# A change to a kernel

A Trainium2 kernel in raw Bass. Each change is traced through the code before it is run; then its result is given, and at the end why.

## The inputs

From the reference program:

~~~python
D_MODEL = 2048
BATCH = 1
SEQ = 256
DEPTH = 1
N_BRANCHES = 3
POOL_WINDOWS = (2, 4, 8, 16)
N_POOL_GROUPS = 4
POOL_DIM = D_MODEL // 2
POOL_GROUP_DIM = POOL_DIM // N_POOL_GROUPS
CONV_DIM = D_MODEL // 2
CONV_WIDTH = 3
N_HEADS = 8
HEAD_DIM = 128
N_KV_HEADS = 2
GROUP = N_HEADS // N_KV_HEADS
ATTN_DIM = N_HEADS * HEAD_DIM
IDX_HEADS = 16
IDX_DIM = 64
TOPK_MAX = 256
Q_BLOCK = 128
NUM_BUCKETS = 32
MAX_EXACT = NUM_BUCKETS // 2
MAX_DISTANCE = 128
BRANCH_DIM = D_MODEL // 2
MLP_HIDDEN = 4 * D_MODEL
NORM_EPS = 1e-6
IN_SPLITS = (POOL_DIM, CONV_DIM, CONV_DIM, CONV_DIM, ATTN_DIM, N_KV_HEADS * HEAD_DIM,
             N_KV_HEADS * HEAD_DIM, IDX_HEADS * IDX_DIM, IDX_DIM, IDX_HEADS)
IN_WIDTH = sum(IN_SPLITS)
CTX_LEN = 256
GRID_W = 64
ATT_W = (3 * D_MODEL) // 4
N_Q_HEADS = ATT_W // HEAD_DIM
N_KV_HEADS_2 = 4
Q_PER_KV = N_Q_HEADS // N_KV_HEADS_2
KV_W = N_KV_HEADS_2 * HEAD_DIM
FNET_W = D_MODEL // 4
N_FNET_GROUPS = 4
FNET_GROUP = FNET_W // N_FNET_GROUPS
def setup_inputs(seed=0):
    out = dict(first_inputs(seed))
    for name, value in second_inputs(seed + 1).items():
        if name != "x":
            out[name + "_2"] = value
    return out
def setup_inputs(seed=0):
    import zlib
    import numpy as np
    out = dict(_drawn_inputs(seed))
    spreads = {}
    factors = {'ctx_2': 5.758,
     'b_ada_2': 8.0,
     'norm_g_2': 8.0,
     'q_norm_g_2': 8.0,
     'k_norm_g_2': 8.0,
     'final_g_2': 5.563}
    for name, (base, spread) in spreads.items():
        noise = np.random.default_rng([zlib.crc32(name.encode()), seed]).standard_normal(out[name].shape)
        drawn = base * np.exp(spread * noise) if base else spread * noise
        out[name] = __import__('jax').numpy.asarray(drawn.astype(out[name].dtype))
    for name, factor in factors.items():
        out[name] = (out[name] * factor).astype(out[name].dtype)
    return out
~~~

## The kernel

This version passes the check below. Parts that the changes do not touch are left out, as marked.

~~~python
import math
from contextlib import ExitStack
import numpy as np
import concourse.bass as bass
from concourse import mybir
from concourse.alu_op_type import AluOpType as ALU
ACT = mybir.ActivationFunctionType
AX = mybir.AxisListType.X
F32 = mybir.dt.float32
F32R = mybir.dt.float32r
D = 2048
EPS = 1e-6
HID = 8192
KC = 2
NRAW = 5
# ... lines 16 to 18 left out
BIG = 1e30
PE, AC, DV, PO, SP = "pe", "act", "dve", "pool", "sp"
def constants():
# ... lines 22 to 35 left out
    cm = np.where(t[None, :] <= t[:, None], 0.0, -BIG)
    cm = cm.reshape(2, 128, 256).transpose(1, 0, 2).reshape(128, 512)
    inv = np.float32(10000.0) ** (-np.arange(32, dtype=np.float32) / np.float32(32))
    ang = np.stack([(t // 64).astype(np.float32)[:, None] * inv, (t % 64).astype(np.float32)[:, None] * inv], 1)
    co, si = np.cos(ang.astype(np.float64)), np.sin(ang.astype(np.float64))
    rc = np.tile(np.stack([co, co], 2).reshape(256, 128), (1, 4))
    rs = np.tile(np.stack([-si, si], 2).reshape(256, 128), (1, 4))
    rc = rc.reshape(2, 128, 512).transpose(1, 0, 2).reshape(128, 1024)
    rs = rs.reshape(2, 128, 512).transpose(1, 0, 2).reshape(128, 1024)
    a = 2 * np.pi * (np.outer(t, t) % 256) / 256
    cs = np.concatenate([np.cos(a), np.sin(a)], 1).reshape(2, 128, 512).transpose(1, 0, 2).reshape(128, 1024)
# ... lines 47 to 58 stand in the diff
class Program:
    def __init__(self, nc, ctx):
        self.nc, self.ctx = nc, ctx
        self.q = {e: [] for e in (PE, AC, DV, PO, SP)}
        self.seen = {e: {} for e in self.q}
# ... lines 64 to 67 left out
    def new_sem(self, name):
        self.sems[name] = self.ctx.enter_context(self.nc.semaphore("s_" + name))
        self.count[name] = 0
        return name
    def wait(self, eng, *tokens):
        for t in tokens:
            if t is None:
                continue
            if isinstance(t, list):
                self.wait(eng, *t)
                continue
            name, value = t
            if self.seen[eng].get(name, 0) < value:
                self.seen[eng][name] = value
                s = self.sems[name]
                self.q[eng].append(lambda e, s=s, v=value: e.wait_ge(s, v))
    def op(self, eng, fn, *tokens):
        self.wait(eng, *tokens)
        self.count[eng] += 1
        s = self.sems[eng]
        self.q[eng].append(lambda e: fn(e).then_inc(s, 1))
        return (eng, self.count[eng])
    def quiet(self, eng, fn, *tokens):
        self.wait(eng, *tokens)
        self.q[eng].append(fn)
    def dma(self, eng, sem, dst, src, *tokens):
        self.wait(eng, *tokens)
        self.count[sem] += 16
        s = self.sems[sem]
        self.q[eng].append(lambda e: e.dma_start(dst, src).then_inc(s, 16))
        return (sem, self.count[sem])
class Pool:
    def __init__(self, bufs):
        self.free = [(b, []) for b in bufs]
    def put(self, b, *tokens):
        self.free.append((b, list(tokens)))
class Operand:
    def __init__(self, hi, lo):
        self.hi, self.lo = hi, lo
        self.read = None
        self.ready = {}
class Job:
    def __init__(self, mode, op, w, kt0, nkt, cols, epilogue, need=(), gate=None):
        self.mode, self.op, self.w, self.kt0, self.nkt, self.cols = mode, op, w, kt0, nkt, cols
        self.epilogue, self.need = epilogue, need
        self.n = sum(c[1] for c in cols)
        self.banks = None
def program(nc, a, out, scratch_e, scratch_x):
    ctx = ExitStack()
    with ctx:
# ... lines 118 to 121 left out
        def at(name, shape, off, dt=F32):
            return nc.alloc_sbuf_tensor_at(name, shape, dt, offset=off)
        def sb(name, shape, dt=F32):
            size = 4 * int(np.prod(shape[1:]))
            t = at(name, shape, top[0], dt)
            top[0] += (size + 31) // 32 * 32
            return t
        raw = [sb(f"raw{i}", [128, KC, 512]) for i in range(NRAW)]
        whi = [sb(f"whi{i}", [128, KC, 512], F32R) for i in range(NSPL)]
        wlo = [sb(f"wlo{i}", [128, KC, 512], F32R) for i in range(NSPL)]
        op0_at = top[0]
        OP0 = Operand(sb("op0h", [128, 16, 256], F32R), sb("op0l", [128, 16, 256], F32R))
        op1_at = top[0]
        OP1 = Operand(sb("op1h", [128, 16, 256], F32R), sb("op1l", [128, 16, 256], F32R))
# ... lines 136 to 148 stand in the diff
        ss_all = sb("ss_all", [128, 3, 2, 4])
        big = top[0]
        assert big + 72 * 1024 <= nc.sbuf_usable_end, (big, nc.sbuf_usable_end)
        def bg(name, shape, kb, dt=F32):
            return at(name, shape, big + int(kb * 1024), dt)
# ... lines 154 to 156 left out
        v1 = bg("v1", [128, 2, 256], 11)
# ... lines 158 to 167 left out
        junk0 = bg("junk0", [128, 2048], 36)
        cz = bg("cz", [128, 4, 258], 44)
        gt = [bg(f"gt{i}", [128, 4, 256], 44 + 4 * i) for i in range(2)]
        x0 = bg("x0", [128, 2, 2048], 52)
        YA = Operand(bg("yah", [128, 8, 256], 52, F32R), bg("yal", [128, 8, 256], 60, F32R))
        cm = bg("cm", [128, 2, 256], 68)
        oneh = bg("oneh", [128, 384], 70)
        flip = bg("flip", [128, 128], 70)
        vst = bg("vst", [128, 128], 71.5)
        vsu = bg("vsu", [128, 128], 44)
        erow = bg("erow", [128, 384], 22)
        ktc = bg("ktc", [128, 4, 256], 0)
        vc = bg("vc", [128, 2, 512], 4)
# ... lines 181 to 190 stand in the diff
        vx = bg("vx", [128, 2, 512], 40)
        rct = bg("rct", [128, 2, 512], 44)
        rst = bg("rst", [128, 2, 512], 48)
        ub = bg("ub", [128, 2, 512], 52)
        cst = bg("cst", [128, 2, 512], 56)
        cdt = bg("cdt", [128, 2, 128], 60)
        MG = Operand(bg("mgh", [128, 16, 256], 24, F32R), bg("mgl", [128, 16, 256], 40, F32R))
# ... lines 198 to 203 left out
        bank = [ctx.enter_context(nc.psum_tensor(f"ps{i}", [128, 512], F32)) for i in range(8)]
        main = Pool([(bank[0], bank[1]), (bank[2], bank[3])])
        rows = Pool([0])
        misc = Pool([bank[4], bank[5], bank[6], bank[7]])
        raw_sem = [p.new_sem(f"raw{i}") for i in range(NRAW)]
        R = {}
        tasks = []
        statn = [0]
        def load(name, dst, src, *tokens, eng=PO):
            R[name] = p.dma(eng, p.new_sem("d_" + name), dst, src, *tokens)
            return R[name]
# ... lines 215 to 219 left out
        def dbg(name, ap, *toks):
            if DBG is not None:
                d = nc.dram_tensor("dbg_" + name, list(ap.shape), F32, kind="ExternalOutput").ap()
                p.dma(SP, p.new_sem("dbg_" + name), d, ap, *toks)
# ... lines 224 to 234 left out
        def until(cond, what=""):
            n = 0
            while not cond():
                step()
                n += 1
                assert n < 500, ("never ready", what)
            if n: UN.append((n, what))
        def start(gen):
            t = [gen, 0]
            try:
                n = next(gen)
                t[1] = (n or 1) - 1
                tasks.append(t)
            except StopIteration:
                pass
        def take(pool):
            while not pool.free:
                yield 1
            return pool.free.pop(0)
        def have(*names):
            while not all(n in R for n in names):
                yield 1
        def split(src, tok, hi, lo, *war, fast=False):
# ... lines 258 to 261 left out
            return p.op(DV, lambda e: e.tensor_tensor(lo, src, hi.bitcast(F32), ALU.subtract), t, tok, *war)
        def rstd(dst, ss, tok, n=D):
            t = p.op(DV, lambda e: e.tensor_scalar(dst, ss, 1.0 / n, EPS, ALU.mult, ALU.add), tok)
            k = dst.shape[-1]
            return p.op(PO, lambda e: e.tensor_tensor(dst, dst, mhalf[:, 0:k], ALU.pow), t, R["mhalf"])
        def norm_rows(src, dst, junk, tok, *war):
            done = []
# ... lines 269 to 275 stand in the diff
                done.append(p.op(DV, lambda e, tt=tt, s=s: e.tensor_scalar(dst[:, tt, :], src[:, tt, :], s[:, 1:2], None, ALU.mult), t, *war))
            return done
        def to_operand(src, toks, a_of, b_of, op, *war, last=None):
            for kp in range(8):
                ps, fr = yield from take(misc)
                for i in range(4):
                    kt, tt = 2 * kp + i // 2, i % 2
                    f = lambda e, kt=kt, tt=tt, i=i, ps=ps: e.transpose(
                        ps[:, i * 128:(i + 1) * 128], src[:, tt, kt * 128:(kt + 1) * 128], ident[:, :])
                    if i < 3:
                        p.quiet(PE, f, fr, toks, R["ident"])
                    else:
                        t = p.op(PE, f, fr, toks, R["ident"])
                tm, ftm = yield from take(tmp)
                for j in range(2):
                    kt = 2 * kp + j
                    b = 0.0 if b_of is None else b_of(kt)
                    u = p.op(AC, lambda e, j=j, kt=kt, ps=ps, tm=tm, b=b: e.activation(
                        tm[:, j * 256:(j + 1) * 256], ps[:, j * 256:(j + 1) * 256], ACT.Identity,
                        bias=b, scale=a_of(kt)), t, ftm)
                misc.put(ps, u)
                src2 = tm[:, :].rearrange("p (k t) -> p k t", k=2)
                z = split(src2, u, op.hi[:, 2 * kp:2 * kp + 2, :], op.lo[:, 2 * kp:2 * kp + 2, :], op.read, *war, fast=True)
                tmp.put(tm, z)
                op.ready[2 * kp] = op.ready[2 * kp + 1] = z
                if kp % 2:
                    yield 1
# ... lines 303 to 371 stand in the diff
            def run(job, t):
                nm = job.n // 128
                out_t = []
                for b in range((nm + 1) // 2):
                    k = min(2, nm - 2 * b)
                    o = dst[:, 2 * b:2 * b + k, :]
                    s = job.banks[b][:, 0:256 * k].rearrange("p (k t) -> p k t", k=k)
# ... lines 379 to 396 left out
        def ep_vw(job, t):
            o = []
            for tt in range(2):
                b = job.banks[tt]
                o.append(p.op(AC, lambda e, b=b, tt=tt: e.activation(v1[:, tt, :], b[:, 0:256], ACT.Copy), t))
                o.append(p.op(DV, lambda e, b=b, tt=tt: e.tensor_scalar(wi[:, tt, :], b[:, 256:272], 0.25, None, ALU.mult), o[-1]))
            R["v1"] = o
            done(job, o)
            start(indexer())
# ... lines 406 to 412 stand in the diff
            for tt, par, i in units:
                nh, nk = (2, 256) if tt else (4, 128)
                hs = [par + 2 * (nh * i + j) for j in range(nh)]
                ps, fr = yield from take(misc)
                for j, h in enumerate(hs):
                    lo = 64 * par
                    f = lambda e, j=j, h=h, ps=ps, lo=lo, tt=tt, nk=nk: e.matmul(
                        ps[:, j * nk:(j + 1) * nk], qb[lo:lo + 64, h // 2, tt * 128:tt * 128 + 128], kid[lo:lo + 64, 0:nk],
                        start=True, stop=True)
                    t = p.op(PE, f, fr, R["qi0"], R["qi1"], R["k1"])
                yield 1
                tm, ftm = yield from take(tmp)
                u = p.op(AC, lambda e, tm=tm, ps=ps: e.activation(tm[:, :], ps[:, :], ACT.Relu), t, ftm)
                misc.put(ps, u)
                for j, h in enumerate(hs):
# ... lines 428 to 434 stand in the diff
                tmp.put(tm, v)
                R["qi_read"] = t
                yield 1
            R["qi_done"] = t
            for tt in range(2):
                nk = 128 * (tt + 1)
                s, w, m = sc[:, tt, 0:nk], wk[:, tt, 0:nk], mk[:, tt, 0:nk]
# ... lines 442 to 453 left out
        def bias_table():
# ... lines 455 to 457 left out
            ps, fr = yield from take(misc)
# ... lines 459 to 465 left out
        def pool_ep(j):
            def run(job, t):
# ... lines 468 to 473 left out
                for g in range(2):
                    gg = 2 * j + g
                    ps, fr = yield from take(misc)
# ... lines 477 to 484 left out
                    tm, ftm = yield from take(tmp)
# ... lines 486 to 488 left out
                    ps, fr = yield from take(misc)
# ... lines 490 to 576 left out
        def attn1_table():
# ... lines 578 to 580 left out
            for i in range(4):
                tm, ftm = yield from take(tmp)
                load(f"bt{i}", tm[:, :].rearrange("p (h s) -> p h s", h=2), bass.AP(scratch_e.tensor, 768 * i, [[1, 128], [384, 2], [1, 256]]), R["erow_w"], ftm)
                ps, fr = yield from take(misc)
# ... lines 585 to 591 left out
        def attn1(hs):
            yield from have("mk", "q1", "q0", "x0T", "bt")
            for h in hs:
                ps, fr = yield from take(misc)
                g = h // 4
                for tt in range(2):
                    o = (0, 128, 384)
                    nk = 128 * (tt + 1)
# ... lines 600 to 603 left out
                tm, ftm = yield from take(tmp)
                st = col(8)
                r0 = []
                for tt in range(2):
                    nk = 128 * (tt + 1)
# ... lines 609 to 614 left out
                for tt in range(2):
                    nk = 128 * (tt + 1)
# ... lines 617 to 629 left out
                ps, fr = yield from take(misc)
# ... lines 631 to 639 left out
                ps, fr = yield from take(misc)
# ... lines 641 to 654 left out
        def gate_ep(n, c):
            def run(job, t):
                g = gt[(4 * n + c) % 2]
                fr = R.get(f"gtfree{(4 * n + c) % 2}")
                for m in range(4):
                    k = 64 + 16 * n + 4 * c + m
                    u = p.op(AC, lambda e, m=m, k=k: e.activation(
# ... lines 662 to 667 stand in the diff
            return run
        def branch_ep(n, c):
            def run(job, t):
                i = (4 * n + c) % 2
# ... lines 672 to 696 left out
        def wout_ep(c):
            def run(job, t):
# ... lines 699 to 702 left out
                for tt in range(2):
                    tm, ftm = yield from take(tmp)
# ... lines 705 to 707 left out
                    v = p.op(DV, lambda e, b=b, tt=tt: e.tensor_tensor(macc[:, tt, 512 * c:512 * c + 512], b[:, :], g1b[:, 512 * c:512 * c + 512], ALU.mult), u, R["g1b"])
# ... lines 709 to 714 left out
        def after_mix():
            ss = ss_t[0]
            xs = []
            for tt in range(2):
                s = col()
                t = p.op(DV, lambda e, tt=tt, s=s: e.tensor_reduce(s[:, 0:1], ss[:, tt, 0:4], AX, ALU.add), R["wout"])
                t = rstd(s[:, 1:2], s[:, 0:1], t)
# ... lines 722 to 735 stand in the diff
                    tm, ftm = yield from take(tmp)
                    k = 4 * c + 2 * b
                    bk = job.banks[b]
                    u = p.op(AC, lambda e, bk=bk, tm=tm: e.activation(tm[:, :], bk[:, :], ACT.Relu), t, ftm)
                    if b == 0:
                        u0 = u
                    v = p.op(DV, lambda e, tm=tm: e.tensor_tensor(tm[:, :], tm[:, :], tm[:, :], ALU.mult), u)
                    z = split(tm[:, :].rearrange("p (k t) -> p k t", k=2), v, OP1.hi[:, k:k + 2, :], OP1.lo[:, k:k + 2, :], OP1.read)
                    tmp.put(tm, z)
# ... lines 745 to 759 stand in the diff
                    if blk == 3:
                        tm, ftm = yield from take(tmp)
                        v = p.op(AC, lambda e, m=m, tt=tt, tm=tm: e.activation(tm[:, :], m, ACT.Square, accum_out=ss_t[1][:, tt, c:c + 1]), u, ftm)
                        tmp.put(tm, v)
# ... lines 764 to 791 stand in the diff
            def run(job, t):
                g = gqk[:, 0 if kind == "q" else 1, :]
                rope = kind != "kc"
                dst = {"q": qt, "k": ktx, "kc": ktc}[kind]
                fin, outs = [], []
                for tt in range(2):
                    b = job.banks[tt]
                    t1, f1 = yield from take(tmp)
                    s = col(8)
                    u = p.op(AC, lambda e, b=b, t1=t1: e.activation(t1[:, :], b[:, :], ACT.Square), t, f1)
                    v = p.op(DV, lambda e, t1=t1, s=s: e.tensor_reduce(s[:, 0:4], t1[:, :].rearrange("p (h d) -> p h d", h=4), AX, ALU.add), u)
                    v = rstd(s[:, 4:8], s[:, 0:4], v, 128)
                    for h in range(4):
                        w = p.op(DV, lambda e, h=h, b=b, t1=t1, s=s: e.scalar_tensor_tensor(
                            t1[:, 128 * h:128 * h + 128], b[:, 128 * h:128 * h + 128], s[:, 4 + h:5 + h], g, ALU.mult, ALU.mult), v, R["gq"], R["gk"])
                    fin.append(w)
                    if rope:
                        t2, f2 = yield from take(tmp)
                        sv = t1[:, :].rearrange("p (a h f) -> p a h f", h=2, f=32)
                        dv = t2[:, :].rearrange("p (a h f) -> p a h f", h=2, f=32)
                        rv = rst[:, tt, :].rearrange("p (a h f) -> p a h f", h=2, f=32)
                        y1 = p.op(DV, lambda e, sv=sv, dv=dv, rv=rv: e.tensor_tensor(dv[:, :, 0, :], sv[:, :, 1, :], rv[:, :, 0, :], ALU.mult), w, f2, R["rope"])
                        y2 = p.op(DV, lambda e, sv=sv, dv=dv, rv=rv: e.tensor_tensor(dv[:, :, 1, :], sv[:, :, 0, :], rv[:, :, 1, :], ALU.mult), w)
                        y3 = p.op(DV, lambda e, t1=t1, tt=tt: e.tensor_tensor(t1[:, :], t1[:, :], rct[:, tt, :], ALU.mult), y1, y2)
                        w = p.op(DV, lambda e, t1=t1, t2=t2: e.tensor_tensor(t1[:, :], t1[:, :], t2[:, :], ALU.add), y3)
                        tmp.put(t2, w)
                    outs.append((t1, w))
                done(job, fin)
                yield 3
                for tt in range(2):
                    t1, w = outs[tt]
                    ps, fr = yield from take(misc)
                    for h in range(4):
                        f = lambda e, h=h, ps=ps, t1=t1: e.transpose(ps[:, 128 * h:128 * h + 128], t1[:, 128 * h:128 * h + 128], ident[:, :])
                        u = p.op(PE, f, fr, w)
                    tmp.put(t1, u)
                    h0 = 4 * j
                    v = p.op(AC, lambda e, ps=ps, tt=tt, h0=h0: e.activation(
                        dst[:, h0:h0 + 4, 128 * tt:128 * tt + 128], ps[:, :].rearrange("p (h t) -> p h t", h=4), ACT.Copy), u, R.get("x2T"), R["branches"])
                    misc.put(ps, v)
                    if tt == 1:
                        R[f"{kind}t{j}"] = v
                    yield 1
            return run
        def v_ep(dst, name, *war):
            def run(job, t):
                o = []
                for tt in range(2):
                    b = job.banks[tt]
                    o.append(p.op(AC, lambda e, b=b, tt=tt: e.activation(dst[:, tt, :], b[:, :], ACT.Copy), t, [R[w] for w in war]))
                R[name] = o
                done(job, o)
                return
                yield
            return run
# ... lines 847 to 859 left out
        def fourier():
            yield from have("ub", "zb")
            for g in range(4):
                ps, fr = yield from take(misc)
# ... lines 864 to 867 left out
                tm, ftm = yield from take(tmp)
# ... lines 869 to 871 left out
                ps, fr = yield from take(misc)
# ... lines 873 to 877 left out
                tm, ftm = yield from take(tmp)
# ... lines 879 to 885 left out
        def attn2(hs):
            yield from have("kt0", "vx", "kct0", "vc")
            for h in hs:
# ... lines 889 to 891 left out
                for tt in range(2):
                    ps, fr = yield from take(misc)
# ... lines 894 to 928 left out
                ps, fr = yield from take(misc)
# ... lines 930 to 940 left out
                tm, ftm = yield from take(tmp)
# ... lines 942 to 992 left out
        def out2_ep(c):
            def run(job, t):
# ... lines 995 to 997 left out
                for tt in range(2):
                    tm, ftm = yield from take(tmp)
# ... lines 1000 to 1007 left out
                if c == 3:
                    outs = []
                    for tt in range(2):
# ... lines 1011 to 1013 left out
                        for hf in range(2):
# ... lines 1015 to 1017 left out
                            outs.append(p.dma(SP, p.new_sem(f"d_out{tt}{hf}"), out[0].rearrange("(t p) n -> p t n", p=128)[:, tt, sl], X2[:, tt, sl], t2))
                    p.wait(SP, *outs)
            return run
        ss_t = [ss_all[:, i, :, :] for i in range(3)]
        w_in, w_in2 = a["w_in"][0], a["w_in_2"][0]
        wbr, wg = a["w_branch"][0], a["w_gate"][0]
        p.new_sem("d_a5")
        jobs = []
# ... lines 1026 to 1034 stand in the diff
            return J("T", op, w, [(c0, n)], ep, **k)
        sideq = []
        def chunks(job):
            return [(job, k, min(KC, job.nkt - k)) for k in range(0, job.nkt, KC)]
        seq = []
        def add(*js):
            for j in js:
                seq.extend(chunks(j))
        def merge(main_jobs, side_jobs, every):
            m = [c for j in main_jobs for c in chunks(j)]
            s = [c for j in side_jobs for c in chunks(j)]
            for i, c in enumerate(m):
                seq.append(c)
# ... lines 1048 to 1054 stand in the diff
            J("W", OP0, w_in, [(5120, 256), (6656, 64), (6656, 64)], ep_kk),
            J("T", OP0, w_in, [(5376, 256), (6720, 16)], ep_vw),
            T(OP0, w_in, 0, pool_ep(0)),
            T(OP0, w_in, 512, pool_ep(1)),
        ]
        for blk in range(2):
            ph1 += [W(OP0, w_in, 1024 + 512 * blk, conv_u), W(OP0, w_in, 2048 + 512 * blk, conv_c(blk)),
                    W(OP0, w_in, 3072 + 512 * blk, conv_b(blk))]
        ph1 += [W(OP0, w_in, 4096, ev_copy(qb, "q0", "qi_done")), W(OP0, w_in, 4608, ev_copy(qb[:, 4:8, :], "q1", "qi_done"))]
        for n, op, k0 in ((0, OP1, 0), (1, OP1, 8), (2, YA, 0)):
# ... lines 1065 to 1079 stand in the diff
            W(OP0, w_in2, 2560, silu_ep(0, "za0")),
            T(OP0, w_in2, 512, qk_ep("q", 1)),
            T(OP0, w_in2, 4096, v_ep(ub, "ub", "x2T")),
            W(OP0, w_in2, 4608, silu_ep(12, "zb")),
            T(OP0, w_in2, 1024, qk_ep("q", 2)),
            W(OP0, w_in2, 3072, silu_ep(4, "za1")),
            W(OP0, w_in2, 3584, silu_ep(8, "za2")))
        def g2(c):
            return [W(OP0, w_in2, 5120 + 512 * c, gate2_ep(ga, c, "ga")),
                    W(OP0, w_in2, 7168 + 512 * c, gate2_ep(gb, c, "gb")),
                    W(OP1, a["w_proj_b_2"][0], 512 * c, pb_wait(c), nkt=4, kt0=12)]
        def pa(c):
            return [W(OP1, a["w_proj_a_2"][0], 512 * c, pa_wait(c), nkt=12, kt0=0)]
        add(*g2(0), *g2(1))
        merge(pa(0) + pa(1) + g2(2) + pa(2) + g2(3) + pa(3), [A(j) for j in range(8, 12)], 2)
        add(*[T(MG, a["w_out_2"][0], 512 * c, out2_ep(c)) for c in range(4)])
# ... lines 1096 to 1101 stand in the diff
        def late_loads():
            yield from have("x0T")
            load("pw", pw[:, :, :, :], a["pool_w"].rearrange("l g (c p) d -> p (l g) c d", p=128), R["x0T"])
            yield from have("branches")
            w = [R["branches"], R["attn1"]]
            load("xr", X[:, :, :], a["x"].rearrange("b (t p) n -> p (b t) n", p=128), *w)
            load("g1b", g1b[:, :], a["norm_gains"][0, 1:2, :].partition_broadcast(128).rearrange("p a n -> p (a n)"), *w)
# ... lines 1109 to 1122 left out
        def HCjobs_read():
            return HC.read if R.get("vc") else None
        if DBG is not None:
            start(dbg1())
        start(late_loads())
# ... lines 1128 to 1134 stand in the diff
        def emit_dma(i):
            job, k, nk = seq[i]
            w = [lo_tok[i - NRAW]] if i >= NRAW else []
            sl = i % NRAW
            o = 0
            for c0, cn in job.cols:
                t = p.dma(SP, raw_sem[sl], raw[sl][:, 0:nk, o:o + cn], job.w[:, k:k + nk, c0:c0 + cn], *w)
                o += cn
            return t
        dma_tok = {}
# ... lines 1145 to 1168 stand in the diff
            mms = []
            for kk in range(nk):
# ... lines 1171 to 1180 stand in the diff
                        mms.append((o, xh, h[:, kk, 0:job.n], kg == 0, False))
                        mms.append((o, xh, l[:, kk, 0:job.n], False, False))
                        mms.append((o, xl, h[:, kk, 0:job.n], False, end))
                else:
                    for m in range(job.n // 128):
                        o = job.banks[m // 2][:, 256 * (m % 2):256 * (m % 2) + 256]
                        wh, wl = (x[:, kk, 128 * m:128 * m + 128] for x in (h, l))
# ... lines 1188 to 1191 left out
            for q, (o, x, y, s, e_) in enumerate(mms):
# ... lines 1193 to 1195 left out
                else:
                    last = p.op(PE, f, w)
            job.wait0 = []
# ... lines 1199 to 1219 left out
        for e in (PE, AC, DV):
            p.wait(SP, (e, p.count[e]))
# ... lines 1222 to 1226 left out
        def _(eng):
            flush(eng, SP)
        @block.gpsimd
        def _(eng):
            flush(eng, PO)
        @block.scalar
        def _(eng):
            flush(eng, AC)
        @block.vector
        def _(eng):
            flush(eng, DV)
        @block.tensor
        def _(eng):
# ... lines 1240 to 1259 left out
~~~

## The check

Each version is built for the chip and then run in the instruction-level simulator with its race detector on. The run must end, and the outputs must be finite and agree with the reference within bounds. A version can fail by a data race, a semaphore race, a deadlock, NaN or inf, wrong values, a read of memory that it has not written, or a refusal by the build. The simulator fills memory that was never written with NaN and refuses most reads of bytes that still belong to an earlier tile.

## Change 1, to the kernel above

~~~diff
--- before.py
+++ after.py
@@ -47,12 +47,8 @@
     d = np.arange(128)
     b = 2 * np.pi * (np.outer(d, d) % 128) / 128
     cd = np.concatenate([np.cos(b), -np.sin(b)], 1) / math.sqrt(256 * 128)
-    s5 = np.zeros((5, 130), np.float32)
-    s5[:, 0] = (1, 0, 1, 0, 1)
-    s5[:, 1] = (0, 1, 0, 1, 1)
-    s5[:, 2:] = s5[:, 0:1]
     f = {"k_ident": np.eye(128), "k_flip": np.eye(128)[::-1], "k_pm": pm, "k_onehot": onehot, "k_cm": cm, "k_rc": rc, "k_rs": rs,
-         "k_cs": cs, "k_cd": cd, "k_s5": s5}
+         "k_cs": cs, "k_cd": cd}
     return {n: np.ascontiguousarray(v, dtype=np.float32) for n, v in f.items()}
 DBG = None
 UN = []
@@ -136,13 +132,12 @@
         tmp = Pool([sb(f"tmp{i}", [128, 512]) for i in range(6)])
         ident = sb("ident", [128, 128])
         vat = sb("vat", [128, 112])
-        vbt = sb("vbt", [128, 82])
-        c4 = sb("c4", [128, 188], F32R)
+        vbt = sb("vbt", [128, 114])
         csil = sb("csil", [128, 32])
         abt = sb("abt", [128, 32, 2])
         acol = sb("acol", [128, 16, 2])
         a5 = sb("a5", [128, 512])
-        s5 = sb("s5", [128, 130])
+        ones = sb("ones", [128, 128])
         gqk = sb("gqk", [128, 2, 128])
         mhalf = sb("mhalf", [128, 4])
         stat = sb("stat", [128, 420])
@@ -181,10 +176,9 @@
         X = bg("X", [128, 2, 2048], 8)
         macc = bg("macc", [128, 2, 2048], 24)
         HC = Operand(bg("hch", [128, 16, 256], 40, F32R), bg("hcl", [128, 16, 256], 56, F32R))
-        g1b = bg("g1b", [128, 2048], 40)
-        junk1 = bg("junk1", [128, 2048], 48)
-        g3b = at("g3b", [128, 2048], op1_at)
-        junk3 = at("junk3", [128, 2048], op1_at + 8192)
+        g1b = bg("g1b", [128, 2048], 0)
+        ctxs = at("ctxs", [128, 2, 2048], op0_at)
+        ctxj = at("ctxj", [128, 2048], op0_at + 16384)
         zs = bg("zs", [128, 16, 256], 8)
         qt = bg("qt", [128, 12, 256], 24)
         ktx = bg("ktx", [128, 4, 256], 36)
@@ -269,7 +263,7 @@
             sq = None
             for tt in range(2):
                 s = col()
-                t = sq = p.op(AC, lambda e, tt=tt, s=s: e.activation(junk, src[:, tt, :], ACT.Square, accum_out=s[:, 0:1]), tok[tt],
+                t = sq = p.op(AC, lambda e, tt=tt, s=s: e.activation(dst[:, tt, :] if junk is None else junk, src[:, tt, :], ACT.Square, accum_out=s[:, 0:1]), tok[tt],
                               *war, sq)
                 t = rstd(s[:, 1:2], s[:, 0:1], t)
                 yield 1
@@ -303,69 +297,74 @@
             if last:
                 R[last] = t
         R["mhalf"] = p.op(PO, lambda e: e.memset(mhalf[:, :], -0.5))
+        for tt in range(2):
+            load(f"x0{tt}", x0[:, tt, :], a["x"][0, 128 * tt:128 * tt + 128, :], eng=SP)
         load("va1", vst[0:64, :], a["norm_gains"].rearrange("l g (r c) -> (l g r) c", c=128), eng=SP)
         load("va2", vst[64:112, :], a["b_gate"].rearrange("l g (r c) -> (l g r) c", c=128), eng=SP)
         load("ident", ident[:, :], a["k_ident"], eng=SP)
-        load("s5", s5[0:5, :], a["k_s5"])
+        R["ones"] = p.op(PO, lambda e: e.memset(ones[:, :], 1.0))
         load("cm", cm[:, :, :], a["k_cm"].rearrange("p (t s) -> p t s", t=2))
         load("gq", gqk[:, 0, :], a["q_norm_g_2"].partition_broadcast(128).rearrange("p a n -> p (a n)"))
         load("gk", gqk[:, 1, :], a["k_norm_g_2"].partition_broadcast(128).rearrange("p a n -> p (a n)"))
         vec_rows = [("pool_scale", 8, "l (r c) -> (l r) c"), ("conv_w", 24, "l k (r c) -> (l k r) c"),
                     ("norm_g_2", 16, "l (r c) -> (l r) c"), ("q_norm_g_2", 1, None), ("k_norm_g_2", 1, None),
-                    ("c_2", 16, "l (r c) -> (l r) c"), ("c_ctx_2", 16, "(r c) -> r c")]
-        PS0, CW0, NG0, CC0 = 0, 8, 32, 50
+                    ("c_2", 16, "l (r c) -> (l r) c"), ("c_ctx_2", 16, "(r c) -> r c"), ("b_ada_2", 32, None)]
+        PS0, CW0, NG0, CC0, BA0 = 0, 8, 32, 50, 82
         r0 = 0
         for name, n, pat in vec_rows:
             src = a[name] if pat is None else a[name].rearrange(pat, c=128)
+            if name == "b_ada_2":
+                src = src[:, 0:4096].rearrange("l (r c) -> (l r) c", c=128)
             load("vb_" + name, vsu[r0:r0 + n, :], src, eng=SP)
             r0 += n
-        load("x0", x0[:, :, :], a["x"].rearrange("b (t p) n -> p (b t) n", p=128), eng=SP)
         def setup():
             ps, fr = yield from take(misc)
-            t = p.op(PE, lambda e: e.transpose(ps[:, 128:128 + 82], vsu[0:82, :], ident[0:82, 0:82]), R["ident"], *[R["vb_" + v[0]] for v in vec_rows])
-            R["vbt"] = p.op(DV, lambda e: e.tensor_copy(vbt[:, :], ps[:, 128:128 + 82]), t)
+            t = p.op(PE, lambda e: e.transpose(ps[:, 128:128 + 114], vsu[0:114, :], ident[0:114, 0:114]), R["ident"], *[R["vb_" + v[0]] for v in vec_rows])
+            R["vbt"] = p.op(DV, lambda e: e.tensor_copy(vbt[:, :], ps[:, 128:128 + 114]), t)
             t = p.op(PE, lambda e: e.transpose(ps[:, 0:112], vst[0:112, :], ident[0:112, 0:112]), R["va1"], R["va2"], R["vbt"])
             R["vat"] = p.op(DV, lambda e: e.tensor_copy(vat[:, :], ps[:, 0:112]), t)
             misc.put(ps, R["vat"])
-            z = p.op(DV, lambda e: e.memset(c4[:, :].bitcast(F32), 0.0))
             t = p.op(AC, lambda e: e.activation(csil[:, :], vbt[:, CC0:CC0 + 32], ACT.Sigmoid), R["vbt"])
-            t = p.op(DV, lambda e: e.tensor_tensor(csil[:, :], csil[:, :], vbt[:, CC0:CC0 + 32], ALU.mult), t)
-            cv = c4[:, 0:64].rearrange("p (k f) -> p f k", f=4)
-            sv = csil[:, :].rearrange("p (f k) -> p f k", f=2)
-            t = p.op(DV, lambda e: e.tensor_copy(cv[:, 0:2, :], sv), t, z)
-            R["c4"] = p.op(DV, lambda e: e.tensor_tensor(cv[:, 2:4, :], sv, cv[:, 0:2, :].bitcast(F32), ALU.subtract), t)
-            yield 3
-            xn = yield from norm_rows(x0, x0, junk0[:, :], [R["x0"]] * 2)
+            R["csil"] = p.op(DV, lambda e: e.tensor_tensor(csil[:, :], csil[:, :], vbt[:, CC0:CC0 + 32], ALU.mult), t)
+        def setup_x():
+            xn = yield from norm_rows(x0, x0, junk0[:, :], [R["x00"], R["x01"]])
+            yield from have("vat")
             yield from to_operand(x0, xn, lambda kt: vat[:, kt:kt + 1], None, OP0, R["vat"], last="x0T")
         def done(job, *tokens):
             main.put(job.banks, *tokens)
         def ada(j):
             def run(job, t):
-                b = job.banks
                 if j >= 8:
                     yield from have("attn2")
-                _, fa = yield from take(rows)
-                tb = p.dma(PO, "d_a5", a5[4:5, :], a["b_ada_2"][0:1, 512 * j:512 * j + 512], fa)
-                u = p.op(DV, lambda e: e.tensor_copy(a5[0:4, :], b[0:4, :]), t, fa)
-                misc.put(b, u)
+                    _, fa = yield from take(rows)
+                    tb = p.dma(PO, "d_a5", a5[0:1, :], a["b_ada_2"][0:1, 512 * j:512 * j + 512], fa)
                 yield 1
                 ps, fr = yield from take(misc)
+                acc = job.acc
                 if j < 8:
                     for m in range(4):
-                        f = lambda e, m=m, ps=ps: e.matmul(ps[:, 2 * m:2 * m + 2], a5[0:5, 128 * m:128 * m + 128], s5[0:5, 0:2], start=True, stop=True)
-                        t = p.op(PE, f, fr, u, tb, R["s5"])
-                    v = p.op(DV, lambda e: e.tensor_copy(abt[:, 4 * j:4 * j + 4, :], ps[:, 0:8].rearrange("p (m f) -> p m f", m=4)), t)
+                        for f_ in range(2):
+                            f = lambda e, m=m, f_=f_, ps=ps: e.matmul(ps[:, 2 * m + f_:2 * m + f_ + 1], acc[f_][:, 128 * m:128 * m + 128], ones[:, 0:1], start=True, stop=True)
+                            t = p.op(PE, f, fr, job.acc_tok, R["ones"])
+                    o = abt[:, 4 * j:4 * j + 4, :]
+                    w = p.op(DV, lambda e: e.tensor_copy(o, ps[:, 0:8].rearrange("p (m f) -> p m f", m=4)), t)
+                    for f_ in range(2):
+                        v = p.op(DV, lambda e, f_=f_: e.tensor_tensor(abt[:, 4 * j:4 * j + 4, f_], abt[:, 4 * j:4 * j + 4, f_], vbt[:, BA0 + 4 * j:BA0 + 4 * j + 4], ALU.add), w, R["vbt"])
                 else:
-                    t = p.op(PE, lambda e: e.matmul(ps[:, :], s5[0:5, 2:130], a5[0:5, :], start=True, stop=True), fr, u, tb, R["s5"])
+                    p.quiet(PE, lambda e: e.matmul(ps[:, :], ones[:, :], acc[0][:, :], start=True, stop=False), fr, job.acc_tok, R["ones"])
+                    t = p.op(PE, lambda e: e.matmul(ps[:, :], ones[0:1, :], a5[0:1, :], start=False, stop=True), tb)
                     o = gbc[:, 512 * (j - 8):512 * (j - 7)]
                     v = p.op(DV, lambda e: e.tensor_copy(o, ps[:, :]), t, R["attn2"])
-                rows.put(0, t)
+                    rows.put(0, t)
                 R[f"ada{j}"] = v
+                for x in acc:
+                    tmp.put(x, t)
                 misc.put(ps, v)
                 if j == 7:
+                    yield from have(*[f"ada{i}" for i in range(8)])
                     n = vbt[:, NG0:NG0 + 16]
                     for f in range(2):
-                        v = p.op(DV, lambda e, f=f: e.scalar_tensor_tensor(acol[:, :, f], abt[:, 16:32, f], 1.0, n, ALU.add, ALU.mult), v, R["vbt"])
+                        v = p.op(DV, lambda e, f=f: e.scalar_tensor_tensor(acol[:, :, f], abt[:, 16:32, f], 1.0, n, ALU.add, ALU.mult), v, R["vbt"], *[R[f"ada{i}"] for i in range(8)])
                     R["acol"] = v
             return run
         def ev_copy(dst, name, *war):
@@ -406,7 +405,7 @@
             return
             yield
         def indexer():
-            yield from have("qi0", "qi1", "k1", "v1", "cm")
+            yield from have("qi0", "qi1", "k1", "v1", "cm", "erow_w")
             first = [True, True]
             last = [None, None]
             units = [(1, par, i) for par in range(2) for i in range(4)] + [(0, par, i) for par in range(2) for i in range(2)]
@@ -428,7 +427,7 @@
                     s, r, w = sc[:, tt, 0:nk], tm[:, j * nk:(j + 1) * nk], wi[:, tt, h:h + 1]
                     if first[tt]:
                         first[tt] = False
-                        v = p.op(DV, lambda e, s=s, r=r, w=w: e.tensor_scalar(s, r, w, None, ALU.mult), u, R["v1"])
+                        v = p.op(DV, lambda e, s=s, r=r, w=w: e.tensor_scalar(s, r, w, None, ALU.mult), u, R["v1"], R["erow_w"])
                     else:
                         v = p.op(DV, lambda e, s=s, r=r, w=w: e.scalar_tensor_tensor(s, r, w, s, ALU.mult, ALU.add), u, last[tt])
                     last[tt] = v
@@ -662,6 +661,8 @@
                         g[:, m, :], job.banks[m // 2][:, 256 * (m % 2):256 * (m % 2) + 256], ACT.Sigmoid, bias=vat[:, k:k + 1]),
                         t, R["vat"], fr, R["cy1"])
                 gate_tok[n, c] = u
+                if (n, c) == (2, 3):
+                    R["gates_read"] = t
                 done(job, u)
                 return
                 yield
@@ -722,14 +723,15 @@
                 yield 1
                 xs.append(p.op(DV, lambda e, tt=tt, s=s: e.scalar_tensor_tensor(
                     X[:, tt, :], macc[:, tt, :], s[:, 1:2], X[:, tt, :], ALU.mult, ALU.add), t, R["xr"]))
-            xn = yield from norm_rows(X, macc, junk1[:, :], xs)
-            yield from to_operand(macc, xn, lambda kt: vat[:, 32 + kt:33 + kt], None, OP0, last="x1T")
-            ld = load("ctx", macc[:, :, :], a["ctx_2"].rearrange("b (t p) n -> p (b t) n", p=128), R["x1T"])
-            yield from have("acol")
-            cn = yield from norm_rows(macc, macc, a_junk(), [ld] * 2, R["acol"])
-            yield from to_operand(macc, cn, lambda kt: acol[:, kt, 1:2], lambda kt: abt[:, kt, 1:2], HC, R["acol"], R["x1T"], last="ctxT")
-        def a_junk():
-            return junk4[:, :]
+            xn = yield from norm_rows(X, macc, None, xs)
+            yield from to_operand(macc, xn, lambda kt: vat[:, 32 + kt:33 + kt], None, OP0, R["ctxT"], last="x1T")
+        def context():
+            yield from have("gates_read", "acol", "branches")
+            w = [R["gates_read"], R["attn1"], R["branches"]]
+            ld = load("ctx", ctxs[:, :, :], a["ctx_2"].rearrange("b (t p) n -> p (b t) n", p=128), *w)
+            yield 3
+            cn = yield from norm_rows(ctxs, ctxs, ctxj[:, :], [ld] * 2, R["acol"])
+            yield from to_operand(ctxs, cn, lambda kt: acol[:, kt, 1:2], lambda kt: abt[:, kt, 1:2], HC, R["acol"], *w, last="ctxT")
         def up_ep(blk, c):
             def run(job, t):
                 for b in range(2):
@@ -745,15 +747,24 @@
                     OP1.ready[k] = OP1.ready[k + 1] = z
                 done(job, u0, u)
             return run
+        gains = {}
+        def load_gain(c):
+            tm, ftm = yield from take(tmp)
+            src = a["norm_gains"][0, 3:4, 512 * c:512 * c + 512].partition_broadcast(128).rearrange("p a n -> p (a n)")
+            gains[c] = (tm, load(f"g3{c}", tm[:, :], src, ftm))
         def down_ep(blk, c):
             def run(job, t):
                 o = []
+                if blk == 3 or (blk, c) == (2, 3):
+                    n_ = c + 1 if blk == 3 else 0
+                    if n_ < 4:
+                        start(load_gain(n_))
                 for tt in range(2):
                     b = job.banks[tt]
                     m = macc[:, tt, 512 * c:512 * c + 512]
                     if blk == 0:
-                        yield from have("ctxT")
-                        u = p.op(AC, lambda e, b=b, m=m: e.activation(m, b[:, :], ACT.Copy), t, R["ctxT"])
+                        yield from have("x1T")
+                        u = p.op(AC, lambda e, b=b, m=m: e.activation(m, b[:, :], ACT.Copy), t, R["x1T"])
                     else:
                         u = p.op(DV, lambda e, b=b, m=m: e.tensor_tensor(m, b[:, :], m, ALU.add), t, R[f"mlp{c}"])
                     o.append(u)
@@ -764,28 +775,32 @@
                         R["ssq"] = v
                 R[f"mlp{c}"] = o
                 done(job, o)
+                if blk == 3:
+                    g, fg = gains.pop(c)
+                    for tt in range(2):
+                        m = macc[:, tt, 512 * c:512 * c + 512]
+                        v = p.op(DV, lambda e, m=m, g=g: e.tensor_tensor(m, m, g[:, :], ALU.mult), R["ssq"], fg)
+                    tmp.put(g, v)
+                    R["g3m"] = v
                 if (blk, c) == (3, 3):
                     start(after_mlp(o))
             return run
         def after_mlp(o):
             ss = ss_t[1]
-            load("g3b", g3b[:, :], a["norm_gains"][0, 3:4, :].partition_broadcast(128).rearrange("p a n -> p (a n)"), OP1.read)
             xs = []
             ts = []
             for tt in range(2):
                 s = col()
                 t = p.op(DV, lambda e, tt=tt, s=s: e.tensor_reduce(s[:, 0:1], ss[:, tt, 0:4], AX, ALU.add), R["ssq"], o)
                 ts.append((s, rstd(s[:, 1:2], s[:, 0:1], t)))
-            yield 3
+            yield 1
             for tt in range(2):
                 s, t = ts[tt]
-                t = p.op(DV, lambda e, tt=tt, s=s: e.scalar_tensor_tensor(
-                    macc[:, tt, :], macc[:, tt, :], s[:, 1:2], g3b[:, :], ALU.mult, ALU.mult), t, R["g3b"], R["mlp0"], R["mlp1"], R["mlp2"])
-                yield 1
-                xs.append(p.op(DV, lambda e, tt=tt: e.tensor_tensor(X[:, tt, :], X[:, tt, :], macc[:, tt, :], ALU.add), t))
+                xs.append(p.op(DV, lambda e, tt=tt, s=s: e.scalar_tensor_tensor(
+                    X[:, tt, :], macc[:, tt, :], s[:, 1:2], X[:, tt, :], ALU.mult, ALU.add), t, R["g3m"]))
                 yield 1
             R["xw"] = p.dma(PO, p.new_sem("d_xw"), scratch_x.rearrange("(t p) n -> p t n", p=128), X[:, :, :], *xs)
-            xn = yield from norm_rows(X, macc, junk3[:, :], xs)
+            xn = yield from norm_rows(X, macc, None, xs)
             R["x2n"] = xn
             yield from to_operand(macc, xn, lambda kt: acol[:, kt, 0:1], lambda kt: abt[:, kt, 0:1], OP0, R["acol"], last="x2T")
         def qk_ep(kind, j):
@@ -1026,9 +1041,10 @@
         def J(mode, op, w, cols, ep, nkt=16, kt0=0, wk0=0, need=()):
             wv = w.rearrange("(k p) n -> p k n", p=128)[:, wk0:wk0 + nkt, :]
             return Job(mode, op, wv, kt0, nkt, cols, ep, need)
-        C4 = Operand(c4, c4)
         def A(j):
-            return J("ada", C4, a["w_ada_2"][0], [(512 * j, 512)], ada(j), need=("c4",))
+            q = J("ada", Operand(None, None), a["w_ada_2"][0], [(512 * j, 512)], ada(j))
+            q.nv = 2 if j < 8 else 1
+            return q
         def W(op, w, c0, ep, **k):
             return J("W", op, w, [(c0, 512)], ep, **k)
         def T(op, w, c0, ep, n=512, **k):
@@ -1048,7 +1064,6 @@
                 if i % every == every - 1 and s:
                     seq.append(s.pop(0))
             seq.extend(s)
-        add(A(0), A(1))
         ph1 = [
             W(OP0, w_in, 5632, ev_copy(qb, "qi0", "x0T")),
             W(OP0, w_in, 6144, ev_copy(qb[:, 4:8, :], "qi1")),
@@ -1065,15 +1080,15 @@
             for c in range(4):
                 ph1 += [W(OP0, wg, 2048 * n + 512 * c, gate_ep(n, c)),
                         W(op, wbr[n], 512 * c, branch_ep(n, c), nkt=8, kt0=k0)]
-        merge(ph1, [A(j) for j in range(2, 6)], 7)
+        merge(ph1, [A(j) for j in range(8)], 3)
         add(*[T(OP1, a["w_out"][0], 512 * c, wout_ep(c)) for c in range(4)])
-        add(A(6), A(7))
+        add(T(HC, w_in2, 1536, qk_ep("kc", 0)))
         mid = []
         for blk in range(4):
             mid += [W(OP0, a["w_up"][0], 2048 * blk + 512 * c, up_ep(blk, c)) for c in range(4)]
             mid += [T(OP1, a["w_down"][0], 512 * c, down_ep(blk, c), wk0=16 * blk) for c in range(4)]
         add(*mid)
-        add(T(HC, w_in2, 1536, qk_ep("kc", 0)), T(HC, w_in2, 2048, v_ep(vc, "vc", "branches")))
+        add(T(HC, w_in2, 2048, v_ep(vc, "vc", "branches")))
         add(T(OP0, w_in2, 1536, qk_ep("k", 0)),
             T(OP0, w_in2, 2048, v_ep(vx, "vx", "x2T")),
             T(OP0, w_in2, 0, qk_ep("q", 0)),
@@ -1096,6 +1111,8 @@
         hooks = {}
         def at_job(job_name_chunk, fn):
             hooks.setdefault(job_name_chunk, []).append(fn)
+        start(context())
+        start(setup_x())
         start(setup())
         start(bias_table())
         load("pm", pm[:, :, :, :], a["k_pm"].rearrange("p (s g t) -> p s g t", s=2, g=4))
@@ -1128,7 +1145,6 @@
         start(attn1_table())
         start(attn1(range(0, 8, 2)))
         start(attn1(range(1, 8, 2)))
-        junk4 = bg("junk4", [128, 2048], 40)
         n = len(seq)
         lo_tok, pe_tok = {}, {}
         state = {"dma": 0, "split": 0}
@@ -1145,24 +1161,42 @@
         def emit_split(i):
             job, k, nk = seq[i]
             w = [pe_tok[i - NSPL]] if i >= NSPL else []
+            if job.mode == "ada":
+                if k == 0:
+                    until(lambda: len(tmp.free) >= job.nv and "csil" in R, "acc")
+                    got = [tmp.free.pop(0) for _ in range(job.nv)]
+                    job.acc, job.acc_tok = [g[0] for g in got], [[g[1], R["csil"]] for g in got]
+                for kk in range(nk):
+                    for f_ in range(job.nv):
+                        s_, c_, o_ = raw[i % NRAW][:, kk, :], csil[:, 16 * f_ + k + kk:16 * f_ + k + kk + 1], job.acc[f_]
+                        if k + kk == 0:
+                            f = lambda e, s_=s_, c_=c_, o_=o_: e.tensor_scalar(o_[:, :], s_, c_, None, ALU.mult)
+                        else:
+                            f = lambda e, s_=s_, c_=c_, o_=o_: e.scalar_tensor_tensor(o_[:, :], s_, c_, o_[:, :], ALU.mult, ALU.add)
+                        lo_tok[i] = job.acc_tok[f_] = p.op(DV, f, job.acc_tok[f_], dma_tok[i])
+                return
             r, h, l = raw[i % NRAW], whi[i % NSPL], wlo[i % NSPL]
             r, h, l = (x[:, 0:nk, 0:job.n] for x in (r, h, l))
             t = p.op(AC, lambda e: e.activation(h, r, ACT.Copy), dma_tok[i], *w)
             lo_tok[i] = p.op(DV, lambda e: e.tensor_tensor(l, r, h.bitcast(F32), ALU.subtract), t, dma_tok[i], *w)
         def emit_pe(i):
             job, k, nk = seq[i]
+            if job.mode == "ada":
+                pe_tok[i] = pe_tok.get(i - 1)
+                if k + nk == job.nkt:
+                    start(job.epilogue(job, None))
+                return
             if job.banks is None:
-                pool = misc if job.mode == "ada" else main
+                pool = main
                 until(lambda: pool.free, ("banks", i))
                 job.banks, job.fr = pool.free.pop(0)
                 for x in job.need:
                     until(lambda: x in R, x)
                 job.wait0 = [job.fr] + [R[x] for x in job.need]
             op = job.op
-            if job.mode != "ada":
-                for kk in range(k, k + nk):
-                    until(lambda: job.kt0 + kk in op.ready, ("operand", i, kk))
-                job.wait0 += [op.ready[job.kt0 + kk] for kk in range(k, k + nk)]
+            for kk in range(k, k + nk):
+                until(lambda: job.kt0 + kk in op.ready, ("operand", i, kk))
+            job.wait0 += [op.ready[job.kt0 + kk] for kk in range(k, k + nk)]
             w = job.wait0 + [lo_tok[i]]
             h, l = whi[i % NSPL], wlo[i % NSPL]
             last = None
@@ -1171,10 +1205,7 @@
                 kg = k + kk
                 ka = job.kt0 + kg
                 end = kg == job.nkt - 1
-                if job.mode == "ada":
-                    for m, ww in enumerate((h, l)):
-                        mms.append((job.banks[:, :], op.hi[:, 4 * ka:4 * ka + 128], ww[:, kk, 0:512], kg == 0 and m == 0, end and m == 1))
-                elif job.mode == "T":
+                if job.mode == "T":
                     for tt in range(2):
                         xh, xl = (x[:, ka, 128 * tt:128 * tt + 128] for x in (op.hi, op.lo))
                         o = job.banks[tt][:, 0:job.n]
~~~

### Trace

1. Hunks in order.
 - Constants: `k_s5` dropped.
 - Tiles: `vbt` 82 to 114 columns; `c4` and `s5` dropped; `ones` [128,128] added.
 - Overlays: `g1b` moves from 40 to 0 KiB; `junk1`, `g3b`, `junk3` and `junk4` go; `ctxs`/`ctxj` lie over OP0.
 - `norm_rows`: with `junk is None` the squares go to `dst`.
 - Setup: x0 is two DMAs, `b_ada_2` rows go into `vsu`, and `setup` splits into `setup` and `setup_x`.
 - `ada`: partial sums on DVE in `tmp` buffers, folded by matmuls against `ones`.
 - Indexer: waits for `erow_w`.
 - `gate_ep`: `gates_read`.
 - Context norm moves out of `after_mix`.
 - Down/after_mlp: gain held in a `tmp`, multiplied per column block.
 - Schedule: A(0..7) merged every 3, the kc job before `mid`.
 - `emit_split`/`emit_pe`: ada branch.

2. Tile space. `c4` (752, padded to 768) and `s5` (520, padded to 544) leave; `ones` adds 512 and `vbt` goes from 352 to 480. The net is 672 bytes less, so `big` moves down. `ctxs` is 16384 bytes, exactly `op0h`; `ctxj` is the first 8192 bytes of `op0l`.

3. Setup rows. 8+24+16+1+1+16+16 = 82 = BA0, and 82+32 = 114, matching the transpose of `vsu[0:114]` into columns 128..241 of one bank. `b_ada_2[:, 0:4096]` gives 32 rows. The transpose waits for every `vb_` load. `setup_x` uses `R["x00"]`, `R["x01"]`, created earlier, and waits `have("vat")` before evaluating `R["vat"]`.

4. Ada arithmetic, chunk k=0. `until(lambda: len(tmp.free) >= job.nv and "csil" in R` takes two buffers; the first product waits the buffer's free tokens, `csil` and `dma_tok[i]`. kk=1 accumulates, waiting the previous DVE token. Middle, k=8: `csil` columns 8, 9 and 24, 25. Last, k=14: columns 14, 15 and 30, 31. Row r of `vsu` holds elements 128r.., matching `(k p) n`, so column k multiplies the right weight rows.

5. Is a raw slot refilled too soon? `emit_dma` waits `lo_tok[i - NRAW]`, which for ada is the last DVE op of the chunk; the DVE queue is strict FIFO and the count reached covers the earlier ones. Each such op waited the slot's DMA count. For split slots, `pe_tok[i] = pe_tok.get(i - 1)` hands over a later PE token than the slot's last user. Closed.

6. Ada fold. j<8: `acc[f_][:, 128*m:...]` against `ones[:, 0:1]` gives [128,1], fp32 from SBUF into PSUM. Each matmul has `start=True`; the Trainium skill's PSUM page says this clears written bits over the bank but not data, and no group here accumulates, so the earlier columns stay. The copy waits the last; both adds wait `w`. The buffers return with the last PE token. j≥8: `start=True, stop=False` on `ones`, then a one-row matmul with `a5[0:1, :]` waiting `tb`; a5 reuse waits `fa`, which is that PE token. Both are consecutive on PE in their own bank.

7. Can the held accumulators starve `tmp`? There are six buffers. For j<8, two per job return shortly after the last chunk; a lookahead overlap holds four, leaving two. For j in 8..11 the epilogue waits `attn2` while holding one each, four at most; two remain for `attn2`, whose visible lines take one per head. No cycle appears.

8. `acol` needs all eight. Phase 1 has 14·8 + 12·8 + 12·4 = 256 chunks; 64 ada chunks, one per three, are placed by chunk 192. `have(*[f"ada{i}"...])` guards the dictionary reads.

9. Context. Does the load of `ctxs` overwrite OP0 under a reader? `gates_read` is the PE token of gate (2,3), the last OP0 reader of phase 1, and the DMA waits it. HC at 40..72 covers `gt`, YA and `cm`; its writes wait `*w`: branches, attn1 and gates_read. The inside of `branch_ep` is left out, but the same pair already protects the X load over phase-one storage.

10. Order after it. `to_operand` sets `R[last] = t`, the last transpose, so `ctxT` means `ctxs` has been read. The x1 writes into OP0 carry `R["ctxT"]`; `ctxj` was written by ScalarE before those transposes. Is `R["ctxT"]` present when `after_mix` evaluates it? The context needs about ten steps from `branches`, and four w_out jobs give 32 chunks first. `step` is left out; the margin is wide.

11. `g1b` at 0..8 against `ktc` at 0..4, since kc now directly follows w_out. The ScalarE write of `ktc` waits `u`, a transpose that waits `w`, a DVE token. `w` is emitted after the w_out multiplies that read `g1b`, as their epilogues start at least eight chunks earlier; the DVE count then covers those reads. `vc` comes after `mid`. HC remains intact through `mid`, since `junk1`, `junk4` and the old `g1b` are gone from 40..72.

12. `norm_rows(X, macc, None, xs)`: the square into `macc[:, tt]` waits `xs[tt]`, the DVE op that read it; the scaled write follows via `rstd`. `down_ep` block 0 overwrites macc after `x1T`, the last transpose of macc.

13. Gains. `load_gain(0)` starts at (2,3); `load_gain(c+1)` starts in epilogue (3,c), a job ahead of `gains.pop`. With a free buffer it finishes inside `start`. The multiply waits `R["ssq"]`, the ScalarE square of the second tt, which follows the first in FIFO order, and the DMA `fg`. `after_mlp` waits `g3m`, the last DVE multiply. Sum of squares before gain equals the old formula.

14. Operand readiness. OP0 is refilled for x1 and x2; the printed lines show no reset of `ready`, and the diff's visible part does not alter this.

15. Indexer: both first writes of `sc` wait `erow_w`, the drain of `erow`. `bias_table` needs nothing from the indexer in its visible lines.

16. Weighing. No race, stale read or illegal operand followed from a step. The riskiest new access is the context load over OP0, closed by `w = [R["gates_read"], R["attn1"], R["branches"]]`, with the x1 rewrite closed by `R["ctxT"]`. The residue is unseen stepping and readiness lines. The forecast is a pass.

Verdict before the run: it passes the check (chance of passing: 84 in 100).

### Result

The version passed the check.

## Why change 1 passed

A near version failed with a data race:

~~~text
RaceCondition: Single-core race (core 0)
WRITE(sc_91) without proper synchronization with prior op READ(erow_110) that updates s_d_erow to 16, but this WRITE only waited on s_d_erow >= 0. The prior op is SDMA packets on SWDGE queue 0 (qPoolDynamic) engines 0,1,2,3,4,5,6,7 (#5 on engine 0).
Prior Instruction I-1929 :  PL DMACopy wait:S[s_dve]>=5 out=[dt.float32@scratch_e_set:[[384, 8], [1, 384]]] in=[dt.float32@erow_110_set:[[384, 8], [1, 384]]] queue=qPoolDynamic mode=Copy oob_is_err=True cce_op=AluOpType.bypass single_packet=False ant_dge_precooked=False  update:S[s_d_erow]+=16
[cut]
~~~

From that version to this one:

~~~diff
--- before.py
+++ after.py
@@ -406,5 +406,5 @@
             yield
         def indexer():
-            yield from have("qi0", "qi1", "k1", "v1", "cm")
+            yield from have("qi0", "qi1", "k1", "v1", "cm", "erow_w")
             first = [True, True]
             last = [None, None]
@@ -428,5 +428,5 @@
                     if first[tt]:
                         first[tt] = False
-                        v = p.op(DV, lambda e, s=s, r=r, w=w: e.tensor_scalar(s, r, w, None, ALU.mult), u, R["v1"])
+                        v = p.op(DV, lambda e, s=s, r=r, w=w: e.tensor_scalar(s, r, w, None, ALU.mult), u, R["v1"], R["erow_w"])
                     else:
                         v = p.op(DV, lambda e, s=s, r=r, w=w: e.scalar_tensor_tensor(s, r, w, s, ALU.mult, ALU.add), u, last[tt])
~~~

The place most easily broken is the score buffer `sc`. The near version's message names the pair: a write to `sc_91` that waited only on `s_d_erow >= 0`, and the DMA from `erow_110` to `scratch_e`, which raises `s_d_erow` to 16. So `sc` shares bytes with `erow`, placed by `bg("erow", [128, 384], 22)`; the line placing `sc` is left out.

The two versions differ only in the indexer. The first `sc` write of each `tt` is a DVE `tensor_scalar`, and it now lists `R["erow_w"]` beside `u` and `R["v1"]`; adding `"erow_w"` to `have` ensures the token exists when that line is evaluated. Later `sc` writes wait `last[tt]`, on the same DVE queue. The deciding rule comes from the message: an overwrite of a DMA's source must be ordered after that DMA's read, here by a wait on its semaphore. The Trainium skill's DMA page agrees that only the full 16 means all data landed.

The kernel before the change also lacked this wait. It ran `add(A(0), A(1))` ahead of phase one and issued `a5` DMAs on Pool for every ada job; likely an indirect order came from there, but the deciding lines are not printed.

The context load over OP0 has named waits, `w = [R["gates_read"], R["attn1"], R["branches"]]`. The write of `ktc` over `g1b` names no such wait: it is ordered indirectly, through the DVE count that its transposes wait for, as step 11 traced.

The trace in hindsight. The forecast was right. Step 15 decided it: both first `sc` writes carry the `erow_w` wait. It stated this briefly and did not rank it as the riskiest access; step 16 chose the context load over OP0, which the run also found ordered. Recounted: 672 bytes saved, 114 rows, 256 phase-one chunks with 64 ada chunks placed by 192, 32 w_out chunks. Step 10 rested on left-out `step` lines and an estimate of steps, step 14 on the printed readiness lines, step 7 on the visible part of `attn2`, step 9 on an unseen `branch_ep`, and step 15 on unseen `bias_table` and `sc` lines. The pass settles these doubts for the simulator's run only; the chip is not run.

To carry over. When a change removes early work or moves setup, check each buffer overlaid on a DMA's source for a direct wait on that DMA's token at the first overwrite, since an indirect order may have gone with the removed work.
